# A change to a kernel

A Trainium2 kernel in Tile for eight cores. Each change is traced through the code before it is run; then its result is given, and at the end why.

## The reference

~~~python
import jax, jax.numpy as jnp
from jax import lax
import numpy as np
D_MODEL = 1024
BATCH = 1
SEQ = 1024
DEPTH = 1
D_RNN = D_MODEL
RG_HEADS = 4
RG_BLOCK = D_RNN // RG_HEADS
RG_C = 8.0
CONV4_WIDTH = 4
D_CONV = D_MODEL
CONV3_WIDTH = 3
D_FF = ((8 * D_MODEL + 3 * 256 - 1) // (3 * 256)) * 256
PLE_DIM = 256
EPS = 1e-6
IN_SPLITS = (D_RNN, D_RNN, D_CONV, D_CONV, D_CONV, D_MODEL, D_MODEL)
W_IN = sum(IN_SPLITS)
IN_OFFSETS = tuple(int(v) for v in np.cumsum(IN_SPLITS)[:-1])
kernel_name = "hybrid_rglru_shortconv_block"
def rmsnorm(x, g):
    xf = x.astype(jnp.float32)
    y = xf * lax.rsqrt(jnp.mean(xf * xf, axis=-1, keepdims=True) + EPS)
    return (y * g.astype(jnp.float32)).astype(x.dtype)
def causal_depthwise_conv(x, w):
    k_w = w.shape[0]
    t = x.shape[1]
    xp = jnp.pad(x, ((0, 0), (k_w - 1, 0), (0, 0)))
    y = xp[:, 0:t] * w[0]
    for k in range(1, k_w):
        y = y + xp[:, k:k + t] * w[k]
    return y
def block_diag_linear(x, w, b):
    bsz, t, _ = x.shape
    xh = x.reshape(bsz, t, RG_HEADS, RG_BLOCK)
    y = jnp.einsum("bthi,hij->bthj", xh, w) + b
    return y.reshape(bsz, t, RG_HEADS * RG_BLOCK)
def rg_lru(x, w_r, b_r, w_i, b_i, lam):
    r = jax.nn.sigmoid(block_diag_linear(x, w_r, b_r).astype(jnp.float32))
    i = jax.nn.sigmoid(block_diag_linear(x, w_i, b_i).astype(jnp.float32))
    log_a = -RG_C * r * jax.nn.softplus(-lam.astype(jnp.float32))
    a = jnp.exp(log_a)
    mult = jnp.sqrt(-jnp.expm1(2.0 * log_a))
    u = mult * (i * x.astype(jnp.float32))
    def step(h, au):
        a_t, u_t = au
        h = a_t * h + u_t
        return h, h
    h0 = jnp.zeros((x.shape[0], x.shape[2]), jnp.float32)
    _, hs = lax.scan(step, h0, (jnp.swapaxes(a, 0, 1), jnp.swapaxes(u, 0, 1)))
    return jnp.swapaxes(hs, 0, 1).astype(x.dtype)
def hybrid_layer(x, p_i, g_mix, w_in, conv4_w, conv4_b, w_rg_r, b_rg_r, w_rg_i, b_rg_i,
                 lru_lambda, conv3_w, w_out, g_ffn, w_gate_up, w_down, g_ple, w_ple_gate, w_ple):
    h = rmsnorm(x, g_mix)
    z = h @ w_in
    rnn_x, rnn_y, conv_b, conv_c, conv_x, gate_rnn, gate_conv = jnp.split(z, IN_OFFSETS, axis=-1)
    rnn_x = causal_depthwise_conv(rnn_x, conv4_w) + conv4_b
    y_rnn = jax.nn.gelu(rnn_y) * rg_lru(rnn_x, w_rg_r, b_rg_r, w_rg_i, b_rg_i, lru_lambda)
    y_conv = conv_b * causal_depthwise_conv(conv_c * conv_x, conv3_w)
    merged = jax.nn.sigmoid(gate_rnn) * y_rnn + jax.nn.sigmoid(gate_conv) * y_conv
    x = x + merged @ w_out
    h = rmsnorm(x, g_ffn)
    g, u = jnp.split(h @ w_gate_up, 2, axis=-1)
    x = x + (jax.nn.silu(g) * u) @ w_down
    gate = jax.nn.sigmoid(rmsnorm(x, g_ple) @ w_ple_gate)
    x = x + gate * (p_i @ w_ple)
    return x
def setup_float32(seed: int = 0) -> dict:
    key = jax.random.key(0)
    ks = jax.random.split(key, 20)
    def nrm(k, shape, fan_in):
        return jax.random.normal(k, shape, jnp.float32) * (fan_in ** -0.5)
    def gain(k, shape):
        return 1.0 + 0.05 * jax.random.normal(k, shape, jnp.float32)
    def bias(k, shape):
        return 0.02 * jax.random.normal(k, shape, jnp.float32)
    x = jax.random.normal(ks[0], (BATCH, SEQ, D_MODEL), jnp.float32)
    p = jax.random.normal(ks[1], (DEPTH, BATCH, SEQ, PLE_DIM), jnp.float32)
    g_mix = gain(ks[2], (DEPTH, D_MODEL))
    w_in = nrm(ks[3], (DEPTH, D_MODEL, W_IN), D_MODEL)
    conv4_w = nrm(ks[4], (DEPTH, CONV4_WIDTH, D_RNN), CONV4_WIDTH)
    conv4_b = bias(ks[5], (DEPTH, D_RNN))
    w_rg_r = nrm(ks[6], (DEPTH, RG_HEADS, RG_BLOCK, RG_BLOCK), RG_BLOCK)
    b_rg_r = bias(ks[7], (DEPTH, RG_HEADS, RG_BLOCK))
    w_rg_i = nrm(ks[8], (DEPTH, RG_HEADS, RG_BLOCK, RG_BLOCK), RG_BLOCK)
    b_rg_i = bias(ks[9], (DEPTH, RG_HEADS, RG_BLOCK))
    a_c = jax.random.uniform(ks[10], (DEPTH, D_RNN), jnp.float32, minval=0.9, maxval=0.999)
    a0 = a_c ** (1.0 / RG_C)
    lru_lambda = jnp.log(a0) - jnp.log1p(-a0)
    conv3_w = nrm(ks[11], (DEPTH, CONV3_WIDTH, D_CONV), CONV3_WIDTH)
    w_out = nrm(ks[12], (DEPTH, D_MODEL, D_MODEL), D_MODEL)
    g_ffn = gain(ks[13], (DEPTH, D_MODEL))
    w_gate_up = nrm(ks[14], (DEPTH, D_MODEL, 2 * D_FF), D_MODEL)
    w_down = nrm(ks[15], (DEPTH, D_FF, D_MODEL), D_FF)
    g_ple = gain(ks[16], (DEPTH, D_MODEL))
    w_ple_gate = nrm(ks[17], (DEPTH, D_MODEL, D_MODEL), D_MODEL)
    w_ple = nrm(ks[18], (DEPTH, PLE_DIM, D_MODEL), PLE_DIM)
    g_final = gain(ks[19], (D_MODEL,))
    return {"x": x, "p": p, "g_mix": g_mix, "w_in": w_in, "conv4_w": conv4_w,
            "conv4_b": conv4_b, "w_rg_r": w_rg_r, "b_rg_r": b_rg_r, "w_rg_i": w_rg_i,
            "b_rg_i": b_rg_i, "lru_lambda": lru_lambda, "conv3_w": conv3_w, "w_out": w_out,
            "g_ffn": g_ffn, "w_gate_up": w_gate_up, "w_down": w_down, "g_ple": g_ple,
            "w_ple_gate": w_ple_gate, "w_ple": w_ple, "g_final": g_final}
def reference_float32(x, p, g_mix, w_in, conv4_w, conv4_b, w_rg_r, b_rg_r, w_rg_i, b_rg_i,
              lru_lambda, conv3_w, w_out, g_ffn, w_gate_up, w_down, g_ple, w_ple_gate,
              w_ple, g_final):
    for i in range(DEPTH):
        x = hybrid_layer(x, p[i], g_mix[i], w_in[i], conv4_w[i], conv4_b[i], w_rg_r[i],
                         b_rg_r[i], w_rg_i[i], b_rg_i[i], lru_lambda[i], conv3_w[i], w_out[i],
                         g_ffn[i], w_gate_up[i], w_down[i], g_ple[i], w_ple_gate[i], w_ple[i])
    return rmsnorm(x, g_final)
_drawn_inputs = setup_float32
def setup_float32(seed=0):
    import zlib
    import numpy as np
    out = dict(_drawn_inputs(seed))
    spreads = {}
    factors = {'b_rg_r': 62.554, 'b_rg_i': 38.711, 'g_ple': 7.587}
    for name, (base, spread) in spreads.items():
        noise = np.random.default_rng([zlib.crc32(name.encode()), seed]).standard_normal(out[name].shape)
        drawn = base * np.exp(spread * noise) if base else spread * noise
        out[name] = __import__('jax').numpy.asarray(drawn.astype(out[name].dtype))
    for name, factor in factors.items():
        out[name] = (out[name] * factor).astype(out[name].dtype)
    return out
def setup_inputs():
    return {k: jnp.asarray(v).astype(jnp.bfloat16) for k, v in setup_float32(0).items()}
def reference(**inputs):
    out = reference_float32(**{k: v.astype(jnp.float32) for k, v in inputs.items()})
    return jax.tree.map(lambda v: v.astype(jnp.bfloat16), out)
~~~

## The kernel

This version passes the check below. Lines that stand in the diff are not repeated here, as marked.

~~~python
from contextlib import ExitStack
from concourse import mybir, bass
from concourse.masks import make_identity
from concourse.libnrt import PhysicalAddress, get_dma_mask_from_physical, logical_to_physical_core_id
from concourse.replica_groups import get_hbm_peer
BF = mybir.dt.bfloat16
F32 = mybir.dt.float32
ALU = mybir.AluOpType
ACT = mybir.ActivationFunctionType
ET = mybir.EngineType
EPS = 1e-6
GROUPS = [list(range(8))]
HALF = 512
TOK = 64
FFH = 1408
CHUNKS = ((0, 512), (512, 512), (1024, 384))
def input_shard_spec():
    own = ("core_a", "core_b", "hbm")
    return {
        "w_rg_r": (None, None, None, "hbm"),
        "w_rg_i": (None, None, None, "hbm"),
        "b_rg_r": (None, ("core_a", "core_b"), "hbm"),
        "b_rg_i": (None, ("core_a", "core_b"), "hbm"),
        "lru_lambda": (None, own),
        "conv3_w": (None, None, own),
        "conv4_w": (None, None, own),
        "conv4_b": (None, own),
    }
def kernel(tc, ins, outs):
    nc = tc.nc
    pe, act, dve, pool, sp = nc.tensor, nc.scalar, nc.vector, nc.gpsimd, nc.sync
    pid = sp.partition_id()
    oth = (pid // 2) * 2 + (pid + 1) % 2
    with ExitStack() as es:
        cpool = es.enter_context(tc.sbuf_pool(name="const", bufs=1))
        wpool = es.enter_context(tc.sbuf_pool(name="wts", bufs=1))
        spool = es.enter_context(tc.sbuf_pool(name="stream", bufs=2))
        psum = es.enter_context(tc.psum_pool(name="psum", bufs=1))
        es.enter_context(tc.manual_schedule(engines={ET.PE, ET.Activation, ET.SP, ET.DVE, ET.Pool}))
        def mm_tile(name):
# ... lines 41 to 46 stand in the diff
        dve.memset(rowsA[:], 0.0)
        rowsC = cpool.tile([16, 128], BF, name="rowsC")
        dve.memset(rowsC[:], 0.0)
        expo = cpool.tile([128, 2], F32, name="expo")
        dve.memset(expo[:], -0.5)
        mone = cpool.tile([128, 1], F32, name="mone")
# ... lines 53 to 60 stand in the diff
        p1 = ppool.enter_context(tc.sbuf_pool(name="p1", bufs=1))
        queue = []
        def ld(out, in_, limit=896 * 1024):
            q = sp.dma_start(out=out, in_=in_)
            ahead = 0
            for other, size in reversed(queue):
                if ahead + size > limit:
                    tc.add_manual_dep(
                        q.ins, other.ins.name,
                        mybir.DependencyInfo(mybir.DependencyClass.Sync, mybir.DependencyReason.DATA),
                        reason="bound the loads in flight")
                    break
                ahead += size
            size = 2
            for n in out.shape:
                size *= n
            queue.append((q, size))
        x_ap = ins["x"][0]
        xraw = {}
        def load_x(tt):
            xraw[tt] = p1.tile([128, 1024], BF, name=f"xraw{tt}", tag="xraw", bufs=4)
            ld(xraw[tt][:], x_ap[tt * 128:(tt + 1) * 128, :])
        load_x(0)
        act.dma_start(out=rowsA[0:8, :], in_=ins["g_mix"][0].rearrange("(k p) -> k p", p=128))
        act.dma_start(out=rowsA[8:9, :], in_=ins["lru_lambda"][:, :])
        for tt in range(1, 4):
            load_x(tt)
        pool.dma_start(out=rowsA[9:13, :], in_=ins["conv4_w"][0])
        pool.dma_start(out=rowsA[13:14, :], in_=ins["conv4_b"][:, :])
        pool.dma_start(out=rowsA[14:17, :], in_=ins["conv3_w"][0])
        pool.dma_start(out=rowsA[17:18, :], in_=ins["b_rg_r"][0])
        pool.dma_start(out=rowsA[18:19, :], in_=ins["b_rg_i"][0])
        win = {}
        w_in = ins["w_in"][0].rearrange("(k p) c -> p k c", p=128)
# ... lines 95 to 107 stand in the diff
        for gi, nm in enumerate(("w_rg_r", "w_rg_i")):
            flat = ins[nm][0].rearrange("h i j -> (h i) j")
            ld(wrg[:, gi, 0, :], flat[bass.ds(pid * 128, 128), :])
# ... lines 111 to 123 stand in the diff
        pr = cpool.tile([128, 256], BF, name="pr")
        for s in range(2):
            ld(pr[s * 64:(s + 1) * 64, :], ins["p"][0, 0][bass.ds(pid * TOK + s * HALF, TOK), :])
        wgu_v = ins["w_gate_up"][0].rearrange("(k p) c -> p k c", p=128)
        for off, ln in CHUNKS:
            for base in (0, FFH, 2 * FFH, 3 * FFH):
                for kh in range(4):
                    sl = slice(kh * 2, kh * 2 + 2)
                    ld(wgu[:, sl, base + off:base + off + ln], wgu_v[:, sl, base + off:base + off + ln])
        gfin = cpool.tile([128, 512], BF, name="gfin")
        for c in range(2):
            ld(gfin[c * 64:(c + 1) * 64, :], ins["g_final"][c * 512:(c + 1) * 512].partition_broadcast(64))
        xbuf = p1.tile([128, 3 + 1024], BF, name="xbuf")
        vbuf = p1.tile([128, 2 + 1024], BF, name="vbuf")
        for t, n in ((xbuf, 3), (vbuf, 2)):
            dve.memset(t[:, 0:n], 0.0)
        hzero = cpool.tile([128, 1], F32, name="hzero")
        dve.memset(hzero[:], 0.0)
        hprev = [hzero[:]]
        def ft(name):
            return p1.tile([128, 512], F32, name=name, tag="f", bufs=5)
        def bt(name):
            return p1.tile([128, 512], BF, name=name, tag="b", bufs=7)
        colsA = cpool.tile([128, 32], F32, name="colsA")
        colsC = cpool.tile([128, 16], F32, name="colsC")
        def columns(rows, cols, n):
            t = tp_tile("tpr", [128, n])
            pe.transpose(t[:], rows[:], ident[0:n, 0:n])
            dve.tensor_copy(cols[:], t[:])
        gmix = lambda k: colsA[:, k:k + 1]
        lam = colsA[:, 8:9]
        w4 = [colsA[:, 9 + i:10 + i] for i in range(4)]
# ... lines 156 to 161 stand in the diff
        l2 = cpool.tile([128, 4], F32, name="l2")
        cc = cpool.tile([128, 2], F32, name="cc")
        def decay():
            act.activation(lt[:, 1:2], lam, ACT.Abs)
            act.activation(lt[:, 2:3], lt[:, 1:2], ACT.Exp, scale=-1.0)
            pool.tensor_scalar(lt[:, 3:4], lt[:, 2:3], 1.0, None, op0=ALU.add)
            act.activation(lt[:, 4:5], lt[:, 3:4], ACT.Ln)
            pool.tensor_scalar(lt[:, 5:6], lt[:, 3:4], -1.0, 1e-30, op0=ALU.add, op1=ALU.max)
            pool.tensor_tensor(lt[:, 6:7], lt[:, 5:6], mone[:], op=ALU.pow)
            pool.tensor_tensor(l2[:, 0:1], lt[:, 4:5], lt[:, 6:7], op=ALU.mult)
            pool.tensor_scalar(l2[:, 1:2], lt[:, 3:4], 1.0, None, op0=ALU.is_equal)
            pool.tensor_tensor(l2[:, 0:1], l2[:, 0:1], l2[:, 1:2], op=ALU.add)
            pool.tensor_tensor(l2[:, 2:3], l2[:, 0:1], lt[:, 2:3], op=ALU.mult)
            pool.tensor_scalar(l2[:, 3:4], lam, -1.0, 0.0, op0=ALU.mult, op1=ALU.max)
# ... lines 176 to 227 stand in the diff
            b = xbuf
            a0 = ft("cva")
            dve.tensor_scalar(a0[:], b[:, lo:lo + 512], w4[0], b4, op0=ALU.mult, op1=ALU.add)
            for j in range(1, 4):
                a1 = ft("cvb") if j < 3 else p1.tile([128, 512], BF, name="xc", tag="xc", bufs=2)
                dve.scalar_tensor_tensor(a1[:], b[:, lo + j:lo + j + 512], w4[j], a0[:], op0=ALU.mult, op1=ALU.add)
                a0 = a1
            return a0
        def entered(buffers, stream, sems=1):
            c = tc.collective(replica_groups=GROUPS, shared_outs=buffers, sems=sems, stream=stream)
            co = c.__enter__()
            return c, co, co.sems
        mTs = {}
        scrap = cpool.tile([128, 1], F32, name="scrap")
        def preload(func):
# ... lines 243 to 251 stand in the diff
            for arm in tc.SwitchCoreId([ET.Pool], n=128):
                peer = get_hbm_peer(arm.pa)
# ... lines 254 to 264 stand in the diff
            s0 = p1.tile([128, 512], F32, name="s0", tag="s0", bufs=1)
            pool.tensor_scalar(s0[:], vbuf[:, lo:lo + 512], w3[0], None, op0=ALU.mult)
            s1 = p1.tile([128, 512], F32, name="s1", tag="s1", bufs=1)
            pool.tensor_scalar(s1[:], vbuf[:, lo + 1:lo + 513], w3[1], None, op0=ALU.mult)
            s2 = p1.tile([128, 512], F32, name="s2", tag="s2", bufs=1)
            pool.tensor_scalar(s2[:], vbuf[:, lo + 2:lo + 514], w3[2], None, op0=ALU.mult)
            pool.tensor_tensor(s2[:], s2[:], s1[:], op=ALU.add)
            pool.tensor_tensor(s2[:], s2[:], s0[:], op=ALU.add)
            hook("X3")
            mT = spool.tile([128, 8, TOK], BF, name="mT")
            cx, co, (rem,) = entered([mT[:]], f"a{h}")
            psY = block(h, "Y")
            G = bt("G")
# ... lines 278 to 285 stand in the diff
                pe.matmul(pr_[:], wrg[:, gi, 0, :], xcw[:], start=True, stop=False)
# ... lines 287 to 292 stand in the diff
            act.activation(a[:], tr[:], ACT.Exp, bias=cc[:, 0:1], scale=cc[:, 0:1])
            th = ft("th")
            act.activation(th[:], tr[:], ACT.Tanh, bias=cc[:, 1:2], scale=cc[:, 1:2])
            ti = bt("ti")
            act.activation(ti[:], pg[1][:], ACT.Tanh, bias=hb[:, 1:2], scale=0.5)
            hook("rg")
            a2 = ft("a2")
            dve.tensor_tensor(a2[:], a[:], a[:], op=ALU.mult)
            m2 = ft("m2")
            dve.scalar_tensor_tensor(m2[:], a2[:], 1.0, th[:], op0=ALU.add, op1=ALU.mult)
            mu = ft("mu")
            act.activation(mu[:], m2[:], ACT.Sqrt, scale=0.25)
            preload(ACT.Gelu_apprx_tanh)
            wi = ft("wi")
            dve.scalar_tensor_tensor(wi[:], ti[:], 1.0, xcw[:], op0=ALU.add, op1=ALU.mult)
            yc = bt("yc")
            dve.tensor_tensor(yc[:], s2[:], psB[:], op=ALU.mult)
            u = ft("u")
            dve.tensor_tensor(u[:], wi[:], mu[:], op=ALU.mult)
            hs = p1.tile([128, 512], F32, name="hs", tag="hs", bufs=1)
            dve.tensor_tensor_scan(hs[:], a[:], u[:], hprev[0], op0=ALU.mult, op1=ALU.add)
            if h == 0:
                hprev[0] = cpool.tile([128, 1], F32, name="hlast")[:]
                dve.tensor_copy(hprev[0], hs[:, 511:512])
            psR = block(h, "GR")
            tR = bt("tR")
            act.activation(tR[:], psR[:], ACT.Tanh, scale=0.5)
            hook("GR")
            psG = block(h, "GC")
            tG = bt("tG")
            act.activation(tG[:], psG[:], ACT.Tanh, scale=0.5)
            if h == 1:
                preload(ACT.Silu)
            gh = bt("gh")
            dve.tensor_tensor(gh[:], G[:], hs[:], op=ALU.mult)
            e1 = bt("e1")
            dve.scalar_tensor_tensor(e1[:], tR[:], 1.0, gh[:], op0=ALU.add, op1=ALU.mult)
            e2 = bt("e2")
            dve.scalar_tensor_tensor(e2[:], tG[:], 1.0, yc[:], op0=ALU.add, op1=ALU.mult)
            m = p1.tile([128, 512], BF, name="m", tag="m", bufs=2)
            dve.tensor_tensor(m[:], e1[:], e2[:], op=ALU.add)
            n = co.remote_dma_broadcast_einops(mT[:], m[:], remote_sem=rem,
                                               rearrange="R p (S t) -> S p R t", sizes=dict(S=8))
            co.wait_inc(rem, n, acquire=[mT[:]])
            cx.__exit__(None, None, None)
            mTs[h] = mT
        x1 = [spool.tile([128, 512], F32, name=f"x1_{s}", bufs=1) for s in range(2)]
# ... lines 340 to 371 stand in the diff
                pe.matmul(ps[0:64, :ln], lhsT, ra, start=(i == 0), stop=(i == n - 1))
                pe.matmul(ps[64:128, :ln], lhsT, rb, start=(i == 0), stop=(i == n - 1))
        sums = {}
        def w_out_stage(s):
            ps = mm_tile("pso")
# ... lines 377 to 383 stand in the diff
            hT = hTs[s]
            base = 2 * FFH * up + off
            ps = mm_tile("gu")
            colmm(ps, [(hT[:, k % 4, k // 4, :], wgu[:, k, base:base + ln],
                        wgu[:, k, base + FFH:base + FFH + ln]) for k in range(8)], ln)
            pss[s, ci, up] = ps
        def gu_act(s, ci):
            ln = CHUNKS[ci][1]
            sl = sls[ci % 2]
            act.activation(sl[:, :ln], pss[s, ci, 0][:, :ln], ACT.Silu, scale=r_[s])
            dve.scalar_tensor_tensor(avs[s, ci][:, :ln], pss[s, ci, 1][:, :ln], r_[s], sl[:, :ln],
                                     op0=ALU.mult, op1=ALU.mult)
        def gu_chunk(s, ci):
            gu_mm(s, ci, 0)
            gu_mm(s, ci, 1)
            gu_act(s, ci)
        def act_T(s, ci):
            av = avs[s, ci]
            off, ln = CHUNKS[ci]
            nb = ln // 128
            tp = tp_tile("tpa", [128, 4, 2, TOK])
            for j in range(nb):
                pe.transpose(tp[:, j, :, :], av[:, j * 128:(j + 1) * 128], ident[:])
            j0 = off // 128
            dve.tensor_copy(aTs[s][:, j0:j0 + nb, :, :], tp[:, 0:nb, :, :])
        psd = {}
        def down(s, lo, hi, f0=0, fn=512):
            if lo == 0:
                psd[s] = aux_tile("psd")
            for kk in range(lo, hi):
                for c in range(2):
                    pe.matmul(psd[s][c * 64:(c + 1) * 64, 0:fn], aTs[s][:, kk % 11, kk // 11, :],
                              wd[:, kk, c * 512 + f0:c * 512 + f0 + fn], start=(kk == 0), stop=(kk == 21))
            if hi == 22:
                sl = slice(f0, f0 + fn)
                dve.tensor_tensor(xb[s][:, sl], psd[s][:, 0:fn], x1[s][:, sl], op=ALU.add)
                dve.tensor_tensor(x1[s][:, sl], psd[s][:, 0:fn], x1[s][:, sl], op=ALU.add)
                sq = spool.tile([128, 512], BF, name="sqs", tag="sqs", bufs=1)
                st = late.tile([128, 1], F32, name=f"sd{s}{f0}")
                act.activation(sq[:, 0:fn], x1[s][:, sl], ACT.Square, accum_out=st[:])
                sums.setdefault((s, "d"), []).append(st[:])
        def ple_p(s):
            ps = mm_tile("psp")
            colmm(ps, [(pT[:, k, s, :], wpl[:, k, 0:512], wpl[:, k, 512:1024]) for k in range(2)])
            act.activation(pps[s][:], ps[:], ACT.Copy, scale=0.5)
        def ple_q(s, sl):
            pool.tensor_tensor(x1[s][:, sl], x1[s][:, sl], pps[s][:, sl], op=ALU.add)
        psz = {}
        PIECES = (slice(0, 256), slice(256, 512))
        def ple_mm(s, f, ks=(0, 1, 2, 3, 4, 5, 6, 7), first=True, last=True):
            if first:
                psz[s, f] = mm_tile("psz")
            ps = psz[s, f]
            for k in ks:
                for c in range(2):
                    lo = c * 512 + f * 256
                    pe.matmul(ps[c * 64:(c + 1) * 64, 0:256], hTs[s][:, k % 4, k // 4, :], wpg[:, k, lo:lo + 256],
                              start=(first and k == ks[0]), stop=(last and k == ks[-1]))
        fin = {0: [], 1: []}
        def ple_act(s, f):
            sl = PIECES[f]
            act.activation(tgs[s][:, sl], psz[s, f][:, 0:256], ACT.Tanh, scale=r_[s])
        def ple_dve(s, f):
            sl = PIECES[f]
            tg = tgs[s][:, sl]
            dve.tensor_tensor(tg, tg, pps[s][:, sl], op=ALU.mult)
            dve.tensor_tensor(x1[s][:, sl], tg, x1[s][:, sl], op=ALU.add)
            sq = spool.tile([128, 512], BF, name="sqs", tag="sqs", bufs=1)
            st = late.tile([128, 1], F32, name=f"st{s}{f}")
            act.activation(sq[:, 0:256], x1[s][:, sl], ACT.Square, accum_out=st[:])
            fin[s].append(st[:])
        def out_send(s, co, sems):
            ev = wout[:, :, s * 512:(s + 1) * 512]
            for arm in tc.SwitchCoreId([ET.Pool], n=512):
                node, rank = arm.node_id_4, arm.logical % 8
                root = PhysicalAddress.from_phys(
                    logical_to_physical_core_id(arm.logical - rank, node), node_id=node)
                co.remote_dma(ev[:, rank, :], obs[s][:], remote_sem=sems[rank // 4], pid=root.pnc,
                              routing_id=root.rid,
                              dma_engine_mask=get_dma_mask_from_physical(arm.pa.phys, root.phys))
                if rank:
                    for sem, n in ((sems[0], 4), (sems[1], 2)):
                        for i in range(n):
                            co.remote_sem_update(sem, pid=arm.pa.pnc, routing_id=arm.pa.rid, dma_engine_mask=0xFFFF)
            for g, n in ((0, 64), (1, 32)):
                co.wait_inc(sems[g], n, acquire=[ev[:, g * 4:(g + 1) * 4, :]])
        def out_store(s):
            ev = wout[:, :, s * 512:(s + 1) * 512]
            o_v = outs[0][0].rearrange("(s r t) (c f) -> s c t r f", s=2, r=8, c=2)
            for arm in tc.SwitchCoreId([ET.SP], n=512):
                if arm.logical % 8 == 0:
                    for g in range(2):
                        for c in range(2):
# ... lines 477 to 530 stand in the diff
        late = es.enter_context(tc.sbuf_pool(name="late", bufs=1, reuse_waits="tile"))
        sls = [late.tile([128, 512], BF, name=f"sl{i}") for i in range(2)]
        avs = {}
        for s in range(2):
            for ci in range(3 - s):
                avs[s, ci] = late.tile([128, CHUNKS[ci][1]], BF, name=f"av{s}{ci}")
            aTs[s] = late.tile([128, 11, 2, TOK], BF, name=f"aT{s}")
        avs[1, 2] = avs[0, 2]
        wd = late.tile([128, 22, 1024], BF, name="wd")
# ... lines 540 to 546 stand in the diff
        for q in range(22):
# ... lines 548 to 572 stand in the diff
        for k in range(2):
            pe.transpose(tpp[:, k, :, :], pr[:, k * 128:(k + 1) * 128], ident[:])
        dve.tensor_copy(pT[:], tpp[:])
        ALL = slice(0, 512)
# ... lines 577 to 583 stand in the diff
        down(1, 8, 22, 0, 384)
        ple_q(1, A)
        ple_mm(0, 0)
        ple_act(0, 0)
        hidden_T(1, "g_ple", (0, 1, 2))
        ple_dve(0, 0)
        ple_mm(0, 1)
        ple_act(0, 1)
        ple_dve(0, 1)
        down(1, 0, 22, 384, 128)
# ... lines 594 to 600 stand in the diff
        ple_mm(1, 1, (3, 7), False, True)
        ple_act(1, 1)
# ... lines 603 to 611 stand in the diff
        out_store(0)
        out_store(1)
~~~

## The check

Each version is built for the chip and then run in the instruction-level simulator with its race detector on. The run must end, and the outputs must be finite and agree with the reference within bounds. A version can fail by a data race, a semaphore race, a deadlock, NaN or inf, wrong values, a read of memory that it has not written, or a refusal by the build. The simulator fills memory that was never written with NaN and refuses most reads of bytes that still belong to an earlier tile. Tile gives a tile its slot at its first write; tiles of one tag take their slots in the order in which the code first writes them, while other ready work may be reordered; a deadlock over slots is found when the kernel is built.

## Change 1, to the kernel above

~~~diff
--- before.py
+++ after.py
@@ -41,6 +41,8 @@
             return psum.tile([128, 512], F32, name=name, tag="mm", bufs=4)
         def aux_tile(name):
             return psum.tile([128, 512], F32, name=name, tag="aux", bufs=2)
+        def tp_f32(name):
+            return psum.tile([128, 512], F32, name=name, tag="tp", bufs=2)
         def tp_tile(name, shape):
             return psum.tile(shape, BF, name=name, tag="tp", bufs=2)
         rowsA = cpool.tile([32, 128], BF, name="rowsA")
@@ -53,8 +55,14 @@
         dve.memset(mone[:], -1.0)
         ident = cpool.tile([128, 128], BF, name="ident")
         make_identity(nc, ident[:])
-        pair = cpool.tile([128, 128], F32, name="pair")
-        dve.memset(pair[:], 0.0)
+        pairs = {}
+        for kf in (1, 4):
+            pairs[kf] = cpool.tile([128, 128], F32, name=f"pair{kf}")
+            dve.memset(pairs[kf][:], 0.0)
+            for a in range(2):
+                for b in range(2):
+                    dve.tensor_scalar(pairs[kf][a * 64:(a + 1) * 64, b * 64:(b + 1) * 64],
+                                      ident[a * 64:(a + 1) * 64, a * 64:(a + 1) * 64], kf / 1024, None, op0=ALU.mult)
         wout = wpool.tile([128, 8, 1024], BF, name="wout")
         wgu = wpool.tile([128, 8, 5632], BF, name="wgu")
         ppool = es.enter_context(ExitStack())
@@ -95,13 +103,18 @@
         def load_win(name, blk, idx):
             win[name] = p1.tile([128, 8, 128], BF, name="win_" + name)
             ld(win[name][:], w_in[:, :, bass.ds(idx * 128 + blk * 1024, 128)])
+        xs = []
+        def load_xs(s):
+            t = cpool.tile([128, 512], BF, name=f"xs{s}")
+            for c in range(2):
+                ld(t[c * 64:(c + 1) * 64, :],
+                   x_ap[bass.ds(pid * TOK + s * HALF, TOK), c * 512:(c + 1) * 512])
+            xs.append(t)
         load_win("Xw", 0, pid)
         load_win("C", 3, pid)
-        load_x(4)
-        load_x(5)
+        load_xs(0)
+        load_xs(1)
         load_win("X3", 4, pid)
-        load_x(6)
-        load_x(7)
         load_win("Y", 1, pid)
         load_win("B", 2, pid)
         wrg = p1.tile([128, 2, 2, 128], BF, name="wrg")
@@ -111,13 +124,6 @@
             ld(wrg[:, gi, 1, :], flat[bass.ds(oth * 128, 128), :])
         load_win("GR", 5, pid)
         load_win("GC", 6, pid)
-        xs = []
-        for s in range(2):
-            t = cpool.tile([128, 512], BF, name=f"xs{s}")
-            for c in range(2):
-                ld(t[c * 64:(c + 1) * 64, :],
-                   x_ap[bass.ds(pid * TOK + s * HALF, TOK), c * 512:(c + 1) * 512])
-            xs.append(t)
         w_out_v = ins["w_out"][0].rearrange("(k p) c -> p k c", p=128)
         for q in range(8):
             ld(wout[:, q, :], w_out_v[:, q, :])
@@ -156,6 +162,7 @@
         b4 = colsA[:, 13:14]
         w3 = [colsA[:, 14 + i:15 + i] for i in range(3)]
         hb = cpool.tile([128, 2], F32, name="hb")
+        gcol_mix = colsA[:, 0:8].rearrange("p (c j) -> p j c", c=2)
         gcol = {"g_ffn": colsC[:, 0:8].rearrange("p (c j) -> p j c", c=2),
                 "g_ple": colsC[:, 8:16].rearrange("p (c j) -> p j c", c=2)}
         lt = cpool.tile([128, 8], F32, name="lt")
@@ -176,52 +183,49 @@
             pool.tensor_tensor(lt[:, 7:8], l2[:, 2:3], l2[:, 3:4], op=ALU.add)
             pool.tensor_scalar(cc[:, 0:1], lt[:, 7:8], -4.0, None, op0=ALU.mult)
             pool.tensor_scalar(cc[:, 1:2], lt[:, 7:8], 4.0, None, op0=ALU.mult)
-        xT, xns, rss = {}, {}, {}
-        def front_sq(h, g, all_act):
-            if g == 0:
-                xT[h] = p1.tile([128, 8, 512], BF, name=f"xT{h}")
-                xns[h] = []
-            ms = p1.tile([128, 2], F32, name="ms", tag="ms", bufs=4)
-            me = p1.tile([128, 2], F32, name="me", tag="me", bufs=4)
-            rss[h, g] = p1.tile([128, 2], F32, name="rs", tag="rs", bufs=4)
+        xT = [p1.tile([128, 8, 512], BF, name="xT0"), p1.tile([128, 8, 8, TOK], BF, name="xT1")]
+        xns, rss = [], {}
+        def front_sq(g, all_act):
+            ms = p1.tile([128, 2], F32, name="ms", tag="ms", bufs=2)
+            me = p1.tile([128, 2], F32, name="me", tag="me", bufs=2)
+            rss[g] = p1.tile([128, 2], F32, name="rs", tag="rs", bufs=2)
             for i in range(2):
-                xr = xraw[h * 4 + g * 2 + i]
+                xr = xraw[g * 2 + i]
                 sq = p1.tile([128, 1024], BF, name="xn", tag="xn", bufs=4)
-                xns[h].append(sq)
+                xns.append(sq)
                 if i == 0 or all_act:
                     act.activation(sq[:], xr[:], ACT.Square, scale=1.0 / 32, accum_out=ms[:, i:i + 1])
                 else:
                     dve.scalar_tensor_tensor(sq[:], xr[:], 1.0 / 1024, xr[:], op0=ALU.mult, op1=ALU.mult,
                                              accum_out=ms[:, i:i + 1])
             pool.tensor_scalar(me[:], ms[:], EPS, None, op0=ALU.add)
-            pool.tensor_tensor(rss[h, g][:], me[:], expo[:, 0:2], op=ALU.pow)
-        def front_scale(h, g):
+            pool.tensor_tensor(rss[g][:], me[:], expo[:, 0:2], op=ALU.pow)
+        def front_scale(g):
             for i in range(2):
-                dve.tensor_scalar(xns[h][g * 2 + i][:], xraw[h * 4 + g * 2 + i][:], rss[h, g][:, i:i + 1], None,
-                                  op0=ALU.mult)
+                dve.tensor_scalar(xns[g * 2 + i][:], xraw[g * 2 + i][:], rss[g][:, i:i + 1], None, op0=ALU.mult)
         tps = {}
-        def front_Tmm(h, kp, toks, tag="tp"):
-            if toks[0] == 0:
-                tps[h, kp] = psum.tile([128, 2, 512], BF, name="tp", tag=tag, bufs=2 if tag == "tp" else 4)
-            tp = tps[h, kp]
+        def front_T(g, kp, tag):
+            tps[g, kp] = psum.tile([128, 2, 256], BF, name="tp", tag=tag, bufs=2 if tag == "tp" else 4)
             for kk in range(2):
                 k = kp * 2 + kk
-                for i in toks:
-                    pe.transpose(tp[:, kk, i * 128:(i + 1) * 128], xns[h][i][:, k * 128:(k + 1) * 128], ident[:])
-        def front_ev(h, kp, on_act):
+                for i in range(2):
+                    pe.transpose(tps[g, kp][:, kk, i * 128:(i + 1) * 128],
+                                 xns[g * 2 + i][:, k * 128:(k + 1) * 128], ident[:])
+        def front_ev(g, kp, on_act):
             for kk in range(2):
                 k = kp * 2 + kk
+                out = xT[0][:, k, g * 256:(g + 1) * 256]
                 if kk in on_act:
-                    act.activation(xT[h][:, k, :], tps[h, kp][:, kk, :], ACT.Copy, scale=gmix(k))
+                    act.activation(out, tps[g, kp][:, kk, :], ACT.Copy, scale=gmix(k))
                 else:
-                    dve.tensor_scalar(xT[h][:, k, :], tps[h, kp][:, kk, :], gmix(k), None, op0=ALU.mult)
-        def front_T(h, kp):
-            front_Tmm(h, kp, (0, 1, 2, 3))
-            front_ev(h, kp, (0,))
+                    dve.tensor_scalar(out, tps[g, kp][:, kk, :], gmix(k), None, op0=ALU.mult)
+        def block_mm(ps, h, name, lo=0, n=512):
+            for k in range(8):
+                rhs = xT[0][:, k, lo:lo + n] if h == 0 else xT[1][:, :, k, :]
+                pe.matmul(ps[:, lo:lo + n], win[name][:, k, :], rhs, start=(k == 0), stop=(k == 7))
         def block(h, name):
             ps = mm_tile("ps" + name)
-            for k in range(8):
-                pe.matmul(ps[:], win[name][:, k, :], xT[h][:, k, :], start=(k == 0), stop=(k == 7))
+            block_mm(ps, h, name)
             return ps
         def conv4(h):
             lo = h * 512
@@ -243,9 +247,12 @@
             act.activation(scrap[:], hzero[:], func)
         def half(h, hook):
             lo = h * 512
-            xco = p1.tile([128, 512], BF, name="xco", tag="xco", bufs=2)
-            cx, co, (rem,) = entered([xco[:]], f"x{h}")
-            ps = block(h, "Xw")
+            if h == 0:
+                cx, co, rem, xco, ps = first
+            else:
+                xco = p1.tile([128, 512], BF, name="xco", tag="xco", bufs=2)
+                cx, co, (rem,) = entered([xco[:]], f"x{h}")
+                ps = block(h, "Xw")
             act.copy(xbuf[:, 3 + lo:3 + lo + 512], ps[:])
             xcw = conv4(h)
             hook("Xw0")
@@ -254,11 +261,15 @@
                 co.remote_dma(xco[:], xcw[:], remote_sem=rem, pid=peer.peer_pid, routing_id=peer.peer_routing_id,
                               dma_engine_mask=peer.peer_dma_mask)
             co.wait_inc(rem, 16, acquire=[xco[:]])
-            cx.__exit__(None, None, None)
+            if h == 1:
+                cx.__exit__(None, None, None)
             hook("Xw")
             psC = block(h, "C")
             cC = bt("cC")
             act.copy(cC[:], psC[:])
+            if h == 0:
+                share_send(first_xn[0])
+                cx.__exit__(None, None, None)
             hook("C")
             psX = block(h, "X3")
             dve.tensor_tensor(vbuf[:, 2 + lo:2 + lo + 512], cC[:], psX[:], op=ALU.mult)
@@ -278,8 +289,8 @@
             act.activation(G[:], psY[:], ACT.Gelu_apprx_tanh)
             hook("Y")
             preload(ACT.Exp)
-            psB = block(h, "B")
-            hook("B")
+            if h == 0:
+                psB = block(h, "B")
             pg = []
             for gi in range(2):
                 pr_ = aux_tile("rg")
@@ -287,6 +298,8 @@
                 pg.append(pr_)
             for gi in range(2):
                 pe.matmul(pg[gi][:], wrg[:, gi, 1, :], xco[:], start=False, stop=True)
+            if h == 1:
+                psB = block(h, "B")
             tr = ft("tr")
             act.activation(tr[:], pg[0][:], ACT.Tanh, bias=hb[:, 0:1], scale=0.5)
             a = p1.tile([128, 512], F32, name="a", tag="a", bufs=1)
@@ -340,32 +353,34 @@
         xb = [spool.tile([128, 512], BF, name=f"xb_{s}", bufs=1) for s in range(2)]
         r_ = {}
         hTs, aTs = {}, {}
-        def stats_a(s):
+        def stats_a(src, name):
             sq = spool.tile([128, 512], BF, name="sqs", tag="sqs", bufs=1)
-            ss = spool.tile([128, 1], F32, name="ss", tag="ss", bufs=2)
-            act.activation(sq[:], x1[s][:], ACT.Square, accum_out=ss[:])
+            ss = cpool.tile([128, 1], F32, name=name)
+            act.activation(sq[:], src[:], ACT.Square, accum_out=ss[:])
             return ss
-        def stats_b(parts, name):
+        def stats_b(parts, name, psum_tile=None):
             n = len(parts)
             me = cpool.tile([128, n], F32, name=name + "m")
             r = cpool.tile([128, n], F32, name=name)
             for i, (ss, k) in enumerate(parts):
-                pm = aux_tile("pm")
+                pm = (psum_tile or aux_tile)("pm")
                 for j, t in enumerate(ss):
-                    pe.matmul(pm[:, 0:1], pair[:], t, start=(j == 0), stop=(j == len(ss) - 1))
-                dve.tensor_scalar(me[:, i:i + 1], pm[:, 0:1], k / 1024, k * EPS, op0=ALU.mult, op1=ALU.add)
+                    pe.matmul(pm[:, 0:1], pairs[k][:], t, start=(j == 0), stop=(j == len(ss) - 1))
+                dve.tensor_scalar(me[:, i:i + 1], pm[:, 0:1], k * EPS, None, op0=ALU.add)
             pool.tensor_tensor(r[:], me[:], expo[:, 0:n], op=ALU.pow)
             return [r[:, i:i + 1] for i in range(n)]
-        def hidden_T(s, g, js=(0, 1, 2, 3)):
+        def transposed(out, src, gains, js):
             n = len(js)
             tp = tp_tile("tph", [128, n, 2, TOK])
             for i, j in enumerate(js):
-                pe.transpose(tp[:, i, :, :], xb[s][:, j * 128:(j + 1) * 128], ident[:])
+                pe.transpose(tp[:, i, :, :], src[:, j * 128:(j + 1) * 128], ident[:])
+            sl = slice(js[0], js[0] + n)
+            dve.tensor_tensor(out[:, sl, :, :], tp[:],
+                              gains[:, sl, :].unsqueeze(3).to_broadcast([128, n, 2, TOK]), op=ALU.mult)
+        def hidden_T(s, g, js=(0, 1, 2, 3)):
             if js[0] == 0:
                 hTs[s] = spool.tile([128, 4, 2, TOK], BF, name="hT", tag="hT", bufs=2)
-            sl = slice(js[0], js[0] + n)
-            dve.tensor_tensor(hTs[s][:, sl, :, :], tp[:],
-                              gcol[g][:, sl, :].unsqueeze(3).to_broadcast([128, n, 2, TOK]), op=ALU.mult)
+            transposed(hTs[s][:], xb[s], gcol[g], js)
         def colmm(ps, k_pairs, ln=512):
             n = len(k_pairs)
             for i, (lhsT, ra, rb) in enumerate(k_pairs):
@@ -377,7 +392,7 @@
             colmm(ps, [(mTs[s][:, k, :], wout[:, k, 0:512], wout[:, k, 512:1024]) for k in range(8)])
             dve.scalar_tensor_tensor(xb[s][:], ps[:], 0.5, xs[s][:], op0=ALU.mult, op1=ALU.add)
             dve.scalar_tensor_tensor(x1[s][:], ps[:], 0.5, xs[s][:], op0=ALU.mult, op1=ALU.add)
-            sums[s] = stats_a(s)
+            sums[s] = stats_a(x1[s], f"ss{s}")
         pss = {}
         def gu_mm(s, ci, up):
             off, ln = CHUNKS[ci]
@@ -477,54 +492,59 @@
                             sp.dma_start(out=o_v[s, c][:, g * 4:(g + 1) * 4, :],
                                          in_=ev[c * 64:(c + 1) * 64, g * 4:(g + 1) * 4, :])
         warm = tp_tile("warm", [128, 128])
-        for i in range(56):
+        for i in range(50):
             pe.transpose(warm[:], ident[:], ident[:])
-        front_sq(0, 0, False)
-        front_sq(0, 1, True)
-        front_scale(0, 0)
-        front_scale(0, 1)
+        xco0 = p1.tile([128, 512], BF, name="xco", tag="xco", bufs=2)
+        cx0, co0, sems0 = entered([xco0[:], xT[1][:]], "x0", sems=2)
+        front_sq(0, False)
+        front_sq(1, True)
+        front_scale(0)
+        front_scale(1)
         for kp in range(4):
-            front_Tmm(0, kp, (0, 1), "tp" if kp < 2 else "mm")
-        colt = aux_tile("colt")[:].bitcast(BF)[:, 0:32]
-        pe.transpose(colt, rowsA[:], ident[0:32, 0:32])
-        dve.tensor_copy(colsA[:], colt)
+            front_T(0, kp, "tp" if kp < 2 else "mm")
+            if kp == 1:
+                colt = aux_tile("colt")[:].bitcast(BF)[:, 0:32]
+                pe.transpose(colt, rowsA[:], ident[0:32, 0:32])
+                dve.tensor_copy(colsA[:], colt)
+                front_ev(0, 0, (0,))
+        for kp in range(1, 4):
+            front_ev(0, kp, (0,))
+        psXw = mm_tile("psXw")
+        block_mm(psXw, 0, "Xw", 0, 256)
         for kp in range(4):
-            front_Tmm(0, kp, (2, 3))
-            front_ev(0, kp, (0,) if kp < 3 else ())
+            front_T(1, kp, "tp" if kp < 2 else "mm")
+            front_ev(1, kp, (0,) if kp < 3 else ())
+        block_mm(psXw, 0, "Xw", 256, 256)
         decay()
         pool.dma_start(out=rowsC[0:8, :], in_=ins["g_ffn"][0].rearrange("(k p) -> k p", p=128))
         pool.dma_start(out=rowsC[8:16, :], in_=ins["g_ple"][0].rearrange("(k p) -> k p", p=128))
+        first = (cx0, co0, sems0[0], xco0, psXw)
+        xh = p1.tile([128, 8, TOK], BF, name="xh")
+        def share_norm():
+            ss = stats_a(xs[1], "ssx")
+            (r,) = stats_b([([ss[:]], 1)], "rx", tp_f32)
+            xn1 = p1.tile([128, 512], BF, name="xn1")
+            dve.tensor_scalar(xn1[:], xs[1][:], r, None, op0=ALU.mult)
+            return xn1
+        def share_send(xn1):
+            transposed(xh[:].rearrange("p (c j) t -> p j c t", c=2), xn1, gcol_mix, (0, 1, 2, 3))
+            n = co0.remote_dma_broadcast_einops(
+                xT[1][:].rearrange("p r k t -> p r (k t)"), xh[:].rearrange("p k t -> p (k t)"),
+                remote_sem=sems0[1], repeat="R p f -> S p R f")
+            co0.wait_inc(sems0[1], n, acquire=[xT[1][:]])
         def hook0(at):
             if at == "Xw0":
-                front_sq(1, 0, True)
-            elif at == "Xw":
+                first_xn.append(share_norm())
                 dve.tensor_scalar(hb[:], colsA[:, 17:19], 0.5, None, op0=ALU.mult)
-                for a in range(2):
-                    for b in range(2):
-                        dve.tensor_copy(pair[a * 64:(a + 1) * 64, b * 64:(b + 1) * 64],
-                                        ident[a * 64:(a + 1) * 64, a * 64:(a + 1) * 64])
-            elif at == "C":
-                front_sq(1, 1, True)
-                front_scale(1, 0)
-            elif at == "X3":
-                front_scale(1, 1)
-            elif at == "B":
-                for kp in (0, 1):
-                    front_Tmm(1, kp, (0, 1, 2, 3))
-                    front_ev(1, kp, ())
-            elif at == "rg":
-                for kp in (2, 3):
-                    front_Tmm(1, kp, (0, 1, 2, 3))
-                    front_ev(1, kp, ())
+        first_xn = []
         def hook1(at):
             if at == "C":
                 columns(rowsC, colsC, 16)
             elif at == "Y":
                 w_out_stage(0)
-            elif at == "B":
+            elif at == "rg":
                 hidden_T(0, "g_ffn")
-            elif at == "rg":
-                (r_[0],) = stats_b([([sums[0][:]], 1.0)], "r0")
+                (r_[0],) = stats_b([([sums[0][:]], 1)], "r0", tp_f32)
         half(0, hook0)
         half(1, hook1)
         ppool.close()
@@ -540,7 +560,7 @@
         wpg = late.tile([128, 8, 1024], BF, name="wpg")
         wpl = late.tile([128, 2, 1024], BF, name="wpl")
         pT = late.tile([128, 2, 2, TOK], BF, name="pT")
-        tgs = [late.tile([128, 512], F32, name=f"tg{s}") for s in range(2)]
+        tgs = [late.tile([128, 512], F32, name="tg")] * 2
         pps = [late.tile([128, 512], F32, name=f"pp{s}") for s in range(2)]
         obs = [late.tile([128, 512], BF, name=f"ob{s}") for s in range(2)]
         wd_v = ins["w_down"][0].rearrange("(k p) c -> p k c", p=128)
@@ -548,25 +568,25 @@
             ld(wd[:, q, :], wd_v[:, q, :])
         ld(wpl[:], ins["w_ple"][0].rearrange("(k p) c -> p k c", p=128))
         wpg_v = ins["w_ple_gate"][0].rearrange("(k p) c -> p k c", p=128)
-        for q in range(8):
+        for q in (0, 1, 2, 4, 5, 6, 3, 7):
             ld(wpg[:, q, :], wpg_v[:, q, :])
         gu_chunk(0, 0)
-        gu_chunk(0, 1)
+        gu_mm(0, 1, 0)
         w_out_stage(1)
+        gu_mm(0, 1, 1)
+        gu_act(0, 1)
+        hidden_T(1, "g_ffn")
         act_T(0, 0)
-        gu_mm(0, 2, 0)
-        hidden_T(1, "g_ffn")
-        gu_mm(0, 2, 1)
-        gu_act(0, 2)
-        (r_[1],) = stats_b([([sums[1][:]], 1.0)], "r1")
+        (r_[1],) = stats_b([([sums[1][:]], 1)], "r1")
         cx, co, sems = entered([wout[:]], "o", sems=4)
+        gu_chunk(1, 0)
         act_T(0, 1)
-        gu_chunk(1, 0)
-        act_T(0, 2)
         gu_chunk(1, 1)
         act_T(1, 0)
+        gu_chunk(0, 2)
+        act_T(1, 1)
         gu_chunk(1, 2)
-        act_T(1, 1)
+        act_T(0, 2)
         down(0, 0, 22)
         act_T(1, 2)
         tpp = tp_tile("tpp", [128, 2, 2, TOK])
@@ -577,7 +597,7 @@
         A, B = slice(0, 384), slice(384, 512)
         down(1, 0, 8, 0, 384)
         hidden_T(0, "g_ple")
-        (r_[0],) = stats_b([(sums[0, "d"], 4.0)], "h0")
+        (r_[0],) = stats_b([(sums[0, "d"], 4)], "h0")
         ple_p(0)
         ple_p(1)
         ple_q(0, ALL)
@@ -594,7 +614,7 @@
         ple_mm(1, 0, (0, 1, 2, 4, 5, 6), True, False)
         ple_mm(1, 1, (0, 1, 2, 4, 5, 6), True, False)
         hidden_T(1, "g_ple", (3,))
-        rf0, r_[1] = stats_b([(fin[0], 1.0), (sums[1, "d"], 4.0)], "h1")
+        rf0, r_[1] = stats_b([(fin[0], 1), (sums[1, "d"], 4)], "h1")
         ple_q(1, B)
         ple_mm(1, 0, (3, 7), False, True)
         ple_act(1, 0)
@@ -603,9 +623,10 @@
         dve.scalar_tensor_tensor(obs[0][:], x1[0][:], rf0, gfin[:], op0=ALU.mult, op1=ALU.mult)
         out_send(0, co, sems[0:2])
         ple_dve(1, 0)
+        pool.tensor_tensor(x1[1][:, 0:256], x1[1][:, 0:256], gfin[:, 0:256], op=ALU.mult)
         ple_dve(1, 1)
-        dve.tensor_tensor(x1[1][:], x1[1][:], gfin[:], op=ALU.mult)
-        (rf1,) = stats_b([(fin[1], 1.0)], "rf1")
+        pool.tensor_tensor(x1[1][:, 256:512], x1[1][:, 256:512], gfin[:, 256:512], op=ALU.mult)
+        (rf1,) = stats_b([(fin[1], 1)], "rf1")
         dve.tensor_scalar(obs[1][:], x1[1][:], rf1, None, op0=ALU.mult)
         out_send(1, co, sems[2:4])
         cx.__exit__(None, None, None)
~~~

### Trace

1. Hunks, in diff order.
   - `tp_f32`: an F32 tile of one bank on tag "tp".
   - `pairs[1]`, `pairs[4]` replace `pair`, pre-scaled by kf/1024.
   - `load_xs` moves up; `load_x(4..7)` goes.
   - `gcol_mix` views `colsA`.
   - The front works on half 0 only; `xT[1]` becomes [128, 8, 8, 64], filled by broadcast.
   - `half`: `first` carries collective x0, which now exits after `share_send`; `psB` moves for h == 1.
   - `stats_a`, `stats_b`, `transposed`: new signatures.
   - Top level: 50 warm transposes, x0 with sems=2, `share_norm`, `share_send`, new hooks.
   - `tgs` becomes one tile; the wpg load order changes; the gate/up, act_T and down sequence is reordered.
   - Tail: the gfin products move to Pool in two halves.

2. `pairs`. For a, b in 0..1 each 64x64 block is ident's block times kf/1024, so pm at row (b, t) is kf/1024 times the sum over both column halves. `dve.tensor_scalar(me, pm, k * EPS, ..., op0=ALU.add)` then gives k(mean + EPS). For k = 1 and 4 this equals the old `k / 1024, k * EPS` form. The callers now pass ints 1 and 4, which match the dictionary keys. Both values are powers of two, and the bf16 ident loses nothing.

3. PSUM. Tags mm 4, aux 2 and tp 2 make 8 banks; `[128, 2, 256]` BF is 1 KiB, inside one bank. Can the front starve tag mm? First writes go tps[0,2], tps[0,3], psXw, tps[1,2], tps[1,3]. The fifth takes the slot of tps[0,2], whose readers `front_ev(0, 2, ...)` stand earlier in the code. On tp: warm, tps[0,0], tps[0,1], tps[1,0], tps[1,1]; tps[1,0] waits for `front_ev(0, 0, (0,))`, also issued earlier. That evacuation reads `gmix(k)`, and `dve.tensor_copy(colsA[:], colt)` precedes it. The order closes.

4. psXw is filled in two column halves. `block_mm(psXw, 0, "Xw", 0, 256)` opens with start=True at k=0 and ends with stop at k=7 before the 256..511 group starts. The second start clears the bits over the bank, as the Trainium skill's PSUM page says, but not the data, and columns 0..255 receive no later matmul. It is sound.

5. Half 1's xT. Each core normalises `xs[1]`, rows pid*64 + 512, with columns c*512 on partitions c*64. The transpose of block j puts feature c*512 + j*128 + p at (j, c, t), and `xh` viewed as `"p (c j) t -> p j c t"` stores that at k = c*4 + j. `gcol_mix` uses the same (c j) split. The broadcast lands at [p, r, k, t], and `rhs = xT[1][:, :, k, :]` walks r then t, giving token 512 + r*64 + t. 8*64 = 512 columns fit psXw's width.

6. Are the semaphores separate? xco uses `sems0[0]` with 16, the broadcast uses `sems0[1]` with n, and each wait acquires its own buffer. The exit `cx.__exit__` for h == 0 comes after `share_send`, so both transfers sit inside x0. The next `entered`, "a0", stands after hook "X3", later. `first_xn` is appended at hook "Xw0" and indexed after cC, so it exists by then. The helper's internals are not printed; nothing printed opposes it.

7. New names and moved reads. `hb` is written in hook0 "Xw0", before tr reads it. xs[1] is loaded before `share_norm` squares it. `xraw` is read only for g*2+i = 0..3, all loaded. Tags ms, me, rs have 2 buffers for g = 0, 1; xn has 4 for four tiles. Pool's pow reads `me` in SBUF, not `pm` in PSUM, so it is legal.

8. psB for h == 1 now follows the rg matmuls; its only shown reader, `yc`, stands later. In half 1, `hidden_T(0, "g_ffn")` and `stats_b(..., tp_f32)` follow `w_out_stage(0)`, which writes xb[0] and sums[0]. These close.

9. `tgs` is one tile twice. `ple_dve(0, 0)` and `ple_dve(0, 1)` are traced before `ple_act(1, ...)` writes it, and the two pieces are disjoint slices. No value is lost.

10. Reordered gate/up. `sls[ci % 2]`: each `gu_act` writes and reads its slice at once. r_[1] is made before `gu_chunk(1, 0)`. hTs[0] with g_ffn lives until `gu_chunk(0, 2)`, before hidden_T(0, "g_ple"), with two hT buffers. That leaves `avs`.

11. The tiles: `for ci in range(3 - s)` makes avs[0,0], avs[0,1], avs[0,2], avs[1,0], avs[1,1], and `avs[1, 2] = avs[0, 2]` names one tile twice. Does the new order still consume it between writers? The old code ran `gu_act(0, 2)`, then `act_T(0, 2)`, then later `gu_chunk(1, 2)`. The new order is `gu_chunk(0, 2)`, `act_T(1, 1)`, `gu_chunk(1, 2)`, `act_T(0, 2)`, `down(0, 0, 22)`, `act_T(1, 2)`. So `gu_act(1, 2)` writes all 384 columns of the shared tile before `act_T(0, 2)` transposes it.

12. This is one tile object, so its accesses are ordered by the dependency tracking: write s=0, write s=1, read as s=0, read as s=1. No race, no slot wait and no stale-tile refusal follows, and every byte has been written. `aTs[0][:, 8:11, :, :]` receives the activations of the second token group.

13. Consequence. `down(0, 0, 22)` uses `aTs[s][:, kk % 11, kk // 11, :]`, so kk = 8, 9, 10, 19, 20, 21 multiply another group's hidden values: 6 of 22 blocks of the FFN sum for tokens 0..511. Those values belong to unrelated tokens, so roughly a quarter of that contribution is replaced by uncorrelated numbers of like size. They stay finite, enter x1[0], and pass through to the output rows of half 0. Group 1 gets its own values.

14. Tail. The Pool product on x1[1][:, 0:256] follows `ple_dve(1, 0)`, whose Square reads the same slice first and is tracked. x1 and gfin are both in SBUF. The multiplication by gfin comes after the squares, as before.

15. Weighing. The front, the new broadcast and the pool reuse close on the printed lines. The avs aliasing is certain on every schedule and damages half the tokens with finite values. The forecast is wrong values, with the unprinted collective helpers the remaining doubt.

Verdict before the run: it gives wrong values (chance of passing: 3 in 100).

### Result

The version gave wrong values.

~~~text
AssertionError: relative error 2.391258e-01 > 2e-2
assert 0.23912583464643145 < 0.02
~~~

## Trying a fix

Steps 11 to 13 found it: the 2.391258e-01 against 2e-2 is token group 0 reading group 1's chunk-2 activations. A repair must keep `avs[0, 2]` until `act_T(0, 2)`. Aliasing `avs[1, 2]` to `avs[0, 0]`, already consumed, keeps the new order and adds no tile.

~~~diff
--- before.py
+++ after.py
@@ -556,5 +556,5 @@
                 avs[s, ci] = late.tile([128, CHUNKS[ci][1]], BF, name=f"av{s}{ci}")
             aTs[s] = late.tile([128, 11, 2, TOK], BF, name=f"aT{s}")
-        avs[1, 2] = avs[0, 2]
+        avs[1, 2] = avs[0, 0]
         wd = late.tile([128, 22, 1024], BF, name="wd")
         wpg = late.tile([128, 8, 1024], BF, name="wpg")
~~~

`act_T(0, 0)` reads `avs[0, 0]` well before `gu_chunk(1, 2)` overwrites it, and `act_T(1, 2)` needs only 384 of its 512 columns. The new write waits only for transposes issued earlier, so no cycle arises, and the space total is unchanged. The remaining risk is a smaller error in the left-out lines or the front broadcast, which the large one could hide; that weighs little. Chance of passing: 93 in 100.

The patched version passed the check.

The run confirms that the `avs` alias caused the wrong values and that the check passes with it moved; the patched version was not run on a chip. The patch cures the fault and gives up no part of the new order. Moving `act_T(0, 2)` ahead of `gu_chunk(1, 2)` would be another mend, at the cost of part of the new order. No run tested the other hunks alone.

## Why change 1 failed

The deciding rule is that Tile orders conflicting accesses to one tile object as the code traces them, so this is an ordered overwrite that no race check would report. Before the change, `act_T(0, 2)` stood ahead of `gu_chunk(1, 2)`, and that order alone protected the alias. A chip would be expected to go wrong in the same way, since the program itself orders the overwrite (not run).

The trace in hindsight. Steps 11 to 13 decided it, and their counts hold on recounting. The patched version removes the doubt left in step 15: it keeps the broadcast, the PSUM reuse and the `tgs` sharing unchanged and passes, so the unprinted broadcast helper, on which step 6 rested, did not cause the wrong values. Step 13's "roughly a quarter" is 6/22, about 0.27 of the FFN sum, an estimate of that term only. The trace named no second fault, and the run showed none.

To carry over. When a change reorders calls in a kernel where two names, such as two dictionary entries, stand for one tile, list that tile's writes and reads in the new order and check that each value has had its last read before a later write replaces its bytes.
